# A change to a kernel

A Trainium2 kernel in Tile for eight cores. Each change is traced through the code before it is run; then its result is given, and at the end why.

## The inputs

From the reference program:

~~~python
D_MODEL = 1024
BATCH = 1
SEQ = 512
DEPTH = 1
N_META = 16
HEAD_DIM = 64
N_HEADS = 8
N_KV_HEADS = 2
Q_PER_KV = N_HEADS // N_KV_HEADS
ATTN_W = N_HEADS * HEAD_DIM
KV_W = N_KV_HEADS * HEAD_DIM
F_GROUPS = 8
F_GROUP_DIM = 64
F_W = F_GROUPS * F_GROUP_DIM
MIX_W = ATTN_W + F_W
IN_W = ATTN_W + 2 * KV_W + F_W
WINDOW = 128
BLOCK = 128
D_FF = 2816
ALIBI_MAX = 8.0
EPS = 1e-6
NEG = -1e30
kernel_name = "hybrid_swa_fnet_macaron_encoder"
_drawn_inputs = setup_float32
def setup_float32(seed: int = 0) -> dict:
    key = jax.random.key(0)
    ks = jax.random.split(key, 24)
    f32 = jnp.float32
    def nrm(k, shape, scale):
        return jax.random.normal(k, shape, f32) * scale
    def gain(k, n):
        return 1.0 + 0.05 * jax.random.normal(k, (n,), f32)
    return {
        "x": jax.random.normal(ks[0], (BATCH, SEQ, D_MODEL), f32),
        "meta_tokens": nrm(ks[1], (N_META, D_MODEL), 1.0),
        "ffn1_norm": gain(ks[2], D_MODEL),
        "ffn1_w_gate": nrm(ks[3], (D_MODEL, D_FF), D_MODEL ** -0.5),
        "ffn1_w_up": nrm(ks[4], (D_MODEL, D_FF), D_MODEL ** -0.5),
        "ffn1_w_down": nrm(ks[5], (D_FF, D_MODEL), D_FF ** -0.5),
        "mix_norm": gain(ks[6], D_MODEL),
        "w_in": nrm(ks[7], (D_MODEL, IN_W), D_MODEL ** -0.5),
        "q_norm": gain(ks[8], HEAD_DIM),
        "k_norm": gain(ks[9], HEAD_DIM),
        "sink": nrm(ks[10], (N_HEADS,), 0.5),
        "attn_out_norm": gain(ks[11], ATTN_W),
        "fourier_out_norm": gain(ks[12], F_W),
        "w_out": nrm(ks[13], (MIX_W, D_MODEL), MIX_W ** -0.5),
        "ffn2_norm": gain(ks[14], D_MODEL),
        "ffn2_w_gate": nrm(ks[15], (D_MODEL, D_FF), D_MODEL ** -0.5),
        "ffn2_w_up": nrm(ks[16], (D_MODEL, D_FF), D_MODEL ** -0.5),
        "ffn2_w_down": nrm(ks[17], (D_FF, D_MODEL), D_FF ** -0.5),
        "final_norm": gain(ks[18], D_MODEL),
    }
def setup_float32(seed=0):
    import zlib
    import numpy as np
    out = dict(_drawn_inputs(seed))
    spreads = {}
    factors = {'q_norm': 2.879, 'ffn2_norm': 3.946, 'sink': 5.015}
    for name, (base, spread) in spreads.items():
        noise = np.random.default_rng([zlib.crc32(name.encode()), seed]).standard_normal(out[name].shape)
        drawn = base * np.exp(spread * noise) if base else spread * noise
        out[name] = __import__('jax').numpy.asarray(drawn.astype(out[name].dtype))
    for name, factor in factors.items():
        out[name] = (out[name] * factor).astype(out[name].dtype)
    return out
def setup_inputs():
    return {k: jnp.asarray(v).astype(jnp.bfloat16) for k, v in setup_float32(0).items()}
~~~

## The kernel

This version passes the check below. Parts that the changes do not touch are left out, as marked.

~~~python
import math
import ml_dtypes
import numpy as np
import concourse.bass as bass
from concourse import mybir
BF = mybir.dt.bfloat16
F32 = mybir.dt.float32
AF = mybir.ActivationFunctionType
ALU = mybir.AluOpType
AX = mybir.AxisListType
G = [list(range(8))]
EPS = 1e-6
LNEXP = "natural_log_exp_and_others"
SILU = "silu_and_others"
L = 528
FT = [(0, 128), (128, 128), (256, 96)]
# ... lines 17 to 21 left out
        "ffn1_w_down": (ax, None),
        "ffn2_w_gate": (None, ax),
        "ffn2_w_up": (None, ax),
        "ffn2_w_down": (ax, None),
        "sink": (ax,),
    }
def _consts():
    bf = ml_dtypes.bfloat16
    c = {}
    q = np.arange(128)[:, None]
    s = np.arange(384)[None, :] - 128
    d = np.abs(q - s)
    c["band"] = np.where(d <= 128, -d.astype(np.float64), -1e30)
    m = np.arange(16)[None, :]
    c["meta0"] = -np.minimum(np.abs(16 + q - m), 128).astype(np.float64)
    c["metac"] = -128.0 * np.ones((128, 16))
    j = np.arange(64)
    ang = 2 * np.pi * np.outer(j, j) / 64
    cs = np.concatenate([np.cos(ang), np.sin(ang)], 1) / 8.0
    c["cs64"] = np.concatenate([np.zeros((64, 128)), cs], 0)
    off, cols = {}, []
    at = 0
    for k, v in c.items():
        off[k] = (at, at + v.shape[1])
        at += v.shape[1]
# ... lines 47 to 61 stand in the diff
ACT = mybir.EngineType.Activation
DVE = mybir.EngineType.DVE
SP = mybir.EngineType.SP
def kernel(tc, ins, outs):
    nc = tc.nc
    cst_np, off, dr_np, dm_np, pair_np, slope_np = _consts()
    id_d = nc.inline_tensor(np.eye(128).astype(ml_dtypes.bfloat16), name="identc")
    cst_d = nc.inline_tensor(cst_np, name="cst")
    dr_d = nc.inline_tensor(dr_np, name="dftr")
    dm_d = nc.inline_tensor(dm_np, name="dftm")
    pair_d = nc.inline_tensor(pair_np, name="pairm")
    slope_d = nc.inline_tensor(slope_np, name="slopes")
    pid = nc.partition_id()
    def mm(out, lhsT, rhs, start, stop):
        return nc.tensor.matmul(out, lhsT, rhs, start=start, stop=stop, skip_group_check=True)
    def after(ins_, dep):
        tc.add_manual_dep(ins_.ins, dep.ins.name,
                          mybir.DependencyInfo(mybir.DependencyClass.Sync, mybir.DependencyReason.DATA), reason="load order")
    with tc.sbuf_pool(name="sb", bufs=1) as sb, tc.psum_pool(name="ps", bufs=8) as pp, \
            tc.manual_schedule(engines={PE, ACT, DVE, SP}):
        def T(name, shape, dt=BF, tag=None):
            return sb.tile(shape, dt, name=name, tag=tag or name)
        def R(name, shape, dt=BF, bufs=2):
            return sb.tile(shape, dt, name=name, tag=name, bufs=bufs)
        def PS(shape=(128, 512), dt=F32):
            return pp.tile(list(shape), dt, name="ps", tag="ps")
        def bc(ap, i, n):
            ap = ap.unsqueeze(i)
            sh = list(ap.shape)
            sh[i] = n
            return ap.to_broadcast(sh)
        ident = T("ident", [128, 128])
        cst = T("cst_s", [128, cst_np.shape[1]])
        xs = [T(f"xs{i}", [128, 1024], tag=f"big{i}") for i in range(4)]
# ... lines 96 to 102 stand in the diff
        wi = T("wi", [128, 8, 1280])
        wo = T("wo", [128, 8, 1024])
# ... lines 105 to 112 stand in the diff
        xo = T("xo", [66, 1024])
        x = ins["x"]
        nc.scalar.dma_start(out=ident[:], in_=id_d[:, :])
        nc.scalar.dma_start(out=g1r[:], in_=ins["ffn1_norm"].rearrange("(k p) -> k p", p=128))
        for i in range(4):
            nc.sync.dma_start(out=xs[i][:], in_=x[0, i * 128:(i + 1) * 128, :])
            if i == 0:
                nc.sync.dma_start(out=xm[:], in_=ins["meta_tokens"][:, :])
        wgv = ins["ffn1_w_gate"].rearrange("(k p) f -> p k f", p=128)
        wuv = ins["ffn1_w_up"].rearrange("(k p) f -> p k f", p=128)
# ... lines 123 to 129 stand in the diff
            for h in range(2):
                nc.gpsimd.dma_start(out=gr[16 + i:17 + i, h * 64:(h + 1) * 64], in_=ins[nm].rearrange("(o p) -> o p", o=1))
        nc.gpsimd.dma_start(out=gr[18:26, 0:64], in_=ins["attn_out_norm"].rearrange("(k p) -> k p", p=64))
        nc.gpsimd.dma_start(out=gr[18:26, 64:128], in_=ins["fourier_out_norm"].rearrange("(k p) -> k p", p=64))
# ... lines 134 to 139 stand in the diff
        wiv = ins["w_in"].rearrange("(k p) f -> p k f", p=128)
        for k in range(0, 8, 2):
            nc.sync.dma_start(out=wi[:, k:k + 2, :], in_=wiv[:, k:k + 2, :])
        wov = ins["w_out"].rearrange("(h r p) f -> h p r f", h=2, p=64)
        wg2v = ins["ffn2_w_gate"].rearrange("(k p) f -> p k f", p=128)
        wu2v = ins["ffn2_w_up"].rearrange("(k p) f -> p k f", p=128)
        fn = ins["final_norm"]
        def C(name, p0=0, p1=128):
            a, b = off[name]
            return cst[p0:p1, a:b]
        ones = T("ones", [128, 128])
        nc.vector.memset(ones[:], 1.0)
        zz = T("zz", [128, 512])
        nc.vector.memset(zz[:], 0.0)
        blk = T("blk", [128, 128])
        nc.vector.memset(blk[:], 0.0)
        nc.vector.memset(blk[0:64, 0:64], 1.0)
        nc.vector.memset(blk[64:128, 64:128], 1.0)
        epsc = T("epsc", [128, 1], F32)
        nc.vector.memset(epsc[:], EPS)
        eps4 = T("eps4", [128, 1], F32)
        nc.vector.memset(eps4[:], 4 * EPS)
        zero1 = T("zero1", [128, 1], F32)
        nc.vector.memset(zero1[:], 0.0)
# ... lines 164 to 176 stand in the diff
        rb4 = T("rb4", [128, 64], F32)
        rc4r = T("rc4r", [128, 8, 64], F32)
# ... lines 179 to 184 stand in the diff
            nc.scalar.activation(out, t, AF.Exp, scale=-0.5)
        pw = PS()
        for _ in range(5):
            mm(pw[:], zz[:, 0:128], zz[:], True, True)
        xT = T("xT", [128, 8, 528])
        ptx = [PS((128, 2, 512), BF) for _ in range(4)]
        pmeta = PS((128, 15, 16))
        rs = T("rs", [128, 5], F32)
        sqs = T("sqs", [128, 1024])
        sqv = T("sqv", [128, 1024])
        pg = PS((128, 8), BF)
        nc.tensor.transpose(pg[:], g1r[:], ident[0:8, 0:8])
        g1f = T("g1f", [128, 8], F32)
        nc.vector.tensor_copy(g1f[:], pg[:])
        for i in range(4):
            for dt in range(8):
                nc.tensor.transpose(ptx[dt // 2][:, dt % 2, i * 128:(i + 1) * 128], xs[i][:, dt * 128:(dt + 1) * 128], ident[:])
            if i in (0, 2):
                nc.scalar.activation(sqs[:], xs[i][:], AF.Square, accum_out=ss[:, i:i + 1])
            if i == 1:
                nc.vector.scalar_tensor_tensor(sqv[:], xs[i][:], 1.0, xs[i][:], ALU.mult, ALU.mult, accum_out=ss[:, i:i + 1])
                for dt in range(8):
                    mm(pmeta[:, 6 + dt, :], xm[:, dt * 128:(dt + 1) * 128], ident[0:16, 0:16], dt == 0, True)
                nc.vector.tensor_tensor(xT[:, :, 512:528], pmeta[:, 6:14, :], bc(g1f[:], 2, 16), ALU.mult)
        for dt in range(8):
            if dt % 2 == 0:
                nc.vector.tensor_scalar(xT[:, dt, 0:512], ptx[dt // 2][:, dt % 2, :], g1f[:, dt:dt + 1], None, ALU.mult)
            else:
                nc.scalar.mul(xT[:, dt, 0:512], ptx[dt // 2][:, dt % 2, :], g1f[:, dt:dt + 1])
        nc.scalar.activation(sqs[0:16, :], xm[:], AF.Square, accum_out=ss[0:16, 4:5])
        nc.vector.scalar_tensor_tensor(sqv[:], xs[3][:], 1.0, xs[3][:], ALU.mult, ALU.mult, accum_out=ss[:, 3:4])
        rsqrt_act(rs[:], ss[:], 1.0 / 1024, epsc[:])
        dg = T("dg", [128, 4, 128])
        dgm = T("dgm", [16, 16])
        for i in range(4):
            nc.vector.tensor_scalar(dg[:, i, :], ident[:], rs[:, i:i + 1], None, ALU.mult)
        nc.vector.tensor_scalar(dgm[:], ident[0:16, 0:16], rs[0:16, 4:5], None, ALU.mult)
        rb = T("rb", [128, 528], F32)
        a1 = T("a1", [128, 3, 528])
        def glu(f, tg, tu, rbap, dst, view):
            o, n = FT[f]
            t1 = R("t1", [128, 512], F32)
            sl = R("sl", [128, 512])
            u1 = R("u1", [128, 512])
            nc.vector.tensor_tensor(view(t1[0:n, :]), view(tg[0:n, :]), rbap(n), ALU.mult)
            nc.scalar.activation(sl[0:n, :], t1[0:n, :], AF.Silu)
            nc.vector.tensor_tensor(view(u1[0:n, :]), view(tu[0:n, :]), rbap(n), ALU.mult)
            nc.vector.tensor_tensor(dst, u1[0:n, :], sl[0:n, :], ALU.mult)
        idv = lambda ap: ap
        gu = []
        for f in range(3):
            gu.append((PS(), PS()))
        def gup(f, k, w, rhs, meta=False):
            o, n = FT[f]
            for gi in range(2):
                mm(gu[f][gi][0:n, :], w[gi][:, k, o:o + n], rhs, k == 0, k == 7)
                if meta:
                    mm(pmeta[0:n, gi * 3 + f, :], w[gi][:, k, o:o + n], xT[:, k, 512:528], False, k == 7)
        for k in range(4):
            for f in range(3):
                gup(f, k, (wg, wu), xT[:, k, 0:512], True)
        for k in range(4, 8):
            gup(0, k, (wg, wu), xT[:, k, 0:512], True)
            if k == 4:
                prb = PS()
                for i in range(4):
                    mm(prb[:, i * 128:(i + 1) * 128], ones[:], dg[:, i, :], True, True)
                mm(pmeta[:, 14, :], ones[0:16, :], dgm[:], False, True)
                nc.scalar.copy(rb[:, 0:512], prb[:])
# ... lines 254 to 273 stand in the diff
        nc.vector.tensor_copy(gT[:], pgr[:])
        g2c, gmix = gT[:, 8:16], gT[:, 18:26]
        gk = gT[:, 17:18]
        gm5 = T("gm5", [128, 8], F32)
        nc.vector.tensor_scalar(gm5[:], gT[:, 0:8], 0.5, None, ALU.mult)
        gq8 = T("gq8", [128, 1], F32)
        nc.vector.tensor_scalar(gq8[:], gT[:, 16:17], 0.125, None, ALU.mult)
        idn2 = T("idn2", [128, 128])
# ... lines 282 to 290 stand in the diff
                s_ = sem.pop()
                inc = cc.remote_dma_broadcast_einops(out, in_, remote_sem=s_, **kw)
                cc.wait_inc(s_, inc, acquire=[acq])
            pdm = PS((128, 8, 16))
            pd = {}
            def down1(j, fs):
# ... lines 297 to 303 stand in the diff
            for j in range(8):
                if j < 4:
                    down1(j, (2,))
                else:
                    pd[j] = PS()
# ... lines 309 to 343 stand in the diff
                        po_, c0 = (pqk, t) if t < 5 else (pfv, (t + 4) % 5 if t > 5 else 4)
                        if po_ is which:
                            mm(po_[:, c0, :], wi[:, k, 128 * t:128 * t + 128], h1g[:, k, :],
                               k == 0 and t in (0, 5), k == 7)
# ... lines 348 to 391 stand in the diff
            gate2 = cc.last_trigger
            l2 = nc.sync.dma_start(out=wo[0:64, 4:8, :], in_=wov[0, :, 4:8, :])
            after(l2, gate2)
            nc.sync.dma_start(out=wo[64:128, 4:8, :], in_=wov[1, :, 4:8, :])
# ... lines 396 to 412 stand in the diff
                s_ps = PS()
                c0 = 128 if b == 0 else 0
                ba, _ = off["band"]
                mm(s_ps[:, 17:17 + 128 * nb], slopeI[:], cst[:, ba + c0:ba + c0 + 128 * nb], True, False)
                mm(s_ps[:, 0:16], slopeI[:], C("meta0" if b == 0 else "metac"), False, False)
                mm(s_ps[:, 16:17], ones[0:1, :], sinkb[:], False, True)
                sps.append(s_ps)
            pv = PS((128, 5, 64), BF)
# ... lines 421 to 455 stand in the diff
                qT = rcQ[:, 0, b * 128:(b + 1) * 128]
# ... lines 457 to 501 stand in the diff
            for f, (o, n) in enumerate(FT):
# ... lines 503 to 510 stand in the diff
            lt = T("lt", [128, 64], F32)
            mx = T("mx", [128, 8, 64])
            h2T = T("h2T", [128, 8, 64], F32)
            h2b = T("h2b", [128, 8, 64])
            sq4 = T("sq4", [128, 8, 64])
            nc.vector.tensor_tensor(sq3[:, 0:4], rc3[:, 0:4], rc3[:, 0:4], ALU.mult)
            nc.scalar.activation(sq3[:, 4:8], rc3[:, 4:8], AF.Square)
            nc.vector.tensor_tensor(mg[:], rc3[:], bc(gmix, 2, 64), ALU.mult)
# ... lines 519 to 524 stand in the diff
            po2 = [PS((128, 4, 64)) for _ in range(2)]
            for hb in range(2):
                for rr in range(2):
                    for d in range(4):
                        dt = hb * 4 + d
                        for r in range(rr * 4, rr * 4 + 4):
# ... lines 531 to 537 stand in the diff
            pn4 = PS((128, 64))
            for dt in range(8):
                mm(pn4[:], ones[:], sq4[:, dt, :], dt == 0, dt == 7)
# ... lines 541 to 604 stand in the diff
~~~

## The check

Each version is built for the chip and then run in the instruction-level simulator with its race detector on. The run must end, and the outputs must be finite and agree with the reference within bounds. A version can fail by a data race, a semaphore race, a deadlock, NaN or inf, wrong values, a read of memory that it has not written, or a refusal by the build. The simulator fills memory that was never written with NaN and refuses most reads of bytes that still belong to an earlier tile. Tile gives a tile its slot at its first write; tiles of one tag take their slots in the order in which the code first writes them, while other ready work may be reordered; a deadlock over slots is found when the kernel is built.

## Change 1, to the kernel above

~~~diff
--- before.py
+++ after.py
@@ -47,15 +47,14 @@
         cols.append(v)
     cst = np.concatenate(cols, 1).astype(bf)
     l = np.arange(L)
-    k = np.arange(16, L)
+    k = np.arange(1, 265)
     th = 2 * np.pi * ((np.outer(l, k)) % L) / L
     dft = np.stack([np.cos(th), -np.sin(th)], 1) / math.sqrt(L)
-    dr = dft[16:].reshape(4, 128, 2, 512).transpose(1, 0, 2, 3)
+    dr = dft[16:].reshape(4, 128, 2, 264).transpose(1, 0, 2, 3)
     dm = dft[:16]
     pair = np.zeros((128, 128), np.float32)
     for p in range(128):
-        pair[p, p % 64] = 1
-        pair[p, p % 64 + 64] = 1
+        pair[p, p % 32::32] = 1
     slope = np.stack([np.eye(128) * 2.0 ** (-(h + 1)) for h in range(8)])
     return cst, off, np.ascontiguousarray(dr).astype(bf), np.ascontiguousarray(dm).astype(bf), pair, slope.astype(bf)
 PE = mybir.EngineType.PE
@@ -96,7 +95,7 @@
         xm = T("xm", [16, 1024])
         g1r = T("g1r", [8, 128])
         gr = T("gr", [26, 128])
-        gf = T("gf", [128, 512])
+        gf = T("gf", [128, 256])
         wg = T("wg", [128, 8, 352])
         wu = T("wu", [128, 8, 352])
         wd = T("wd", [128, 3, 1024])
@@ -105,8 +104,8 @@
         wg2 = T("wg2", [128, 8, 352])
         wu2 = T("wu2", [128, 8, 352])
         wd2 = T("wd2", [128, 3, 1024])
-        dft = T("dft", [128, 4, 2, 512])
-        dftm = T("dftm_s", [16, 2, 512])
+        dft = T("dft", [128, 4, 2, 264])
+        dftm = T("dftm_s", [16, 2, 264])
         pair = T("pair_s", [128, 128], F32)
         slopeI = T("slopeI", [128, 128])
         sinkb = T("sinkb", [1, 1])
@@ -123,7 +122,6 @@
         for k in range(0, 8, 2):
             nc.sync.dma_start(out=wg[:, k:k + 2, :], in_=wgv[:, k:k + 2, :])
             nc.sync.dma_start(out=wu[:, k:k + 2, :], in_=wuv[:, k:k + 2, :])
-        nc.gpsimd.dma_start(out=cst[:], in_=cst_d[:, :])
         nc.gpsimd.dma_start(out=gr[0:8, :], in_=ins["mix_norm"].rearrange("(k p) -> k p", p=128))
         nc.gpsimd.dma_start(out=gr[8:16, :], in_=ins["ffn2_norm"].rearrange("(k p) -> k p", p=128))
         for i, nm in enumerate(("q_norm", "k_norm")):
@@ -134,6 +132,7 @@
         nc.gpsimd.dma_start(out=sinkb[:], in_=ins["sink"][0:1].rearrange("(p o) -> p o", o=1))
         nc.gpsimd.dma_start(out=xo[0:64, :], in_=x[0, bass.ds(pid * 64, 64), :])
         nc.gpsimd.dma_start(out=xo[64:66, :], in_=ins["meta_tokens"][bass.ds(pid * 2, 2), :])
+        nc.gpsimd.dma_start(out=cst[:], in_=cst_d[:, :])
         nc.gpsimd.dma_start(out=slopeI[:], in_=slope_d[bass.ds(pid, 1), :, :].rearrange("o p f -> (o p) f"))
         for f, (o, n) in enumerate(FT):
             nc.sync.dma_start(out=wd[0:n, f, :], in_=ins["ffn1_w_down"][o:o + n, :])
@@ -164,13 +163,15 @@
         ss = T("ss", [128, 5], F32)
         nc.vector.memset(ss[:], 1.0)
         nc.scalar.preload_act_table_set(LNEXP)
-        st1 = [T(f"st1_{q}", [128, 8, 2, 66]) for q in range(4)]
-        rc1 = [T(f"rc1_{q}", [128, 8, 132]) for q in range(4)]
+        st1 = [T(f"st1_{q}", [128, 8, 2, 64]) for q in range(4)]
+        rc1 = [T(f"rc1_{q}", [128, 8, 128]) for q in range(4)]
+        stm = T("stm", [128, 8, 8, 2])
+        rcm = T("rcm", [128, 8, 16])
         stF = T("stF", [128, 8, 66])
         stQ = T("stQ", [64, 8, 2, 66])
         rcF = T("rcF", [128, 528])
         rcQ = T("rcQ", [64, 2, 528])
-        st3 = T("st3", [128, 8, 64])
+        st3 = T("st3", [128, 512])
         rc3 = T("rc3", [128, 8, 64])
         h2g = T("h2g", [128, 8, 64])
         rc4 = [T(f"rc4_{i}", [128, 8, 256]) for i in range(2)]
@@ -179,6 +180,10 @@
         rc5 = [T(f"rc5_{hh}", [128, 8, 256]) for hh in range(2)]
         fin = [T(f"fin{hh}", [128, 256]) for hh in range(2)]
         rc6 = [T(f"rc6_{hh}", [128, 8, 256]) for hh in range(2)]
+        def warm(n, w=256):
+            pw_ = PS()
+            for _ in range(n):
+                mm(pw_[:, 0:w], zz[:, 0:128], zz[:, 0:w], True, True)
         def rsqrt_act(out, in_, scale, eps_ap, tmp=None):
             t = out if tmp is None else tmp
             nc.scalar.activation(t, in_, AF.Ln, bias=eps_ap, scale=scale)
@@ -254,20 +259,21 @@
                 nc.vector.tensor_copy(rb[:, 512:528], pmeta[:, 14, :])
                 nc.scalar.preload_act_table_set(SILU)
         glu(0, gu[0][0], gu[0][1], lambda n: rb[0:n, 0:512], a1[:, 0, 0:512], idv)
-        for f in (1, 2):
-            for k in range(4, 8):
-                gup(f, k, (wg, wu), xT[:, k, 0:512], True)
-            glu(f, gu[f][0], gu[f][1], lambda n: rb[0:n, 0:512], a1[0:FT[f][1], f, 0:512], idv)
         slm = T("slm", [128, 3, 16])
         t1m = T("t1m", [128, 3, 16], F32)
         u1m = T("u1m", [128, 3, 16])
-        for (f0, f1, n) in ((0, 2, 128), (2, 3, 96)):
+        def glu_meta(f0, f1, n):
             rbm = bc(rb[0:n, 512:528], 1, f1 - f0)
             nc.vector.tensor_tensor(t1m[0:n, f0:f1, :], pmeta[0:n, f0:f1, :], rbm, ALU.mult)
             nc.scalar.activation(slm[0:n, f0:f1, :], t1m[0:n, f0:f1, :], AF.Silu)
             nc.vector.tensor_tensor(u1m[0:n, f0:f1, :], pmeta[0:n, 3 + f0:3 + f1, :], rbm, ALU.mult)
             nc.vector.tensor_tensor(a1[0:n, f0:f1, 512:528], u1m[0:n, f0:f1, :], slm[0:n, f0:f1, :], ALU.mult)
-        nc.scalar.preload_act_table_set(LNEXP)
+        for f in (1, 2):
+            for k in range(4, 8):
+                gup(f, k, (wg, wu), xT[:, k, 0:512], True)
+            glu(f, gu[f][0], gu[f][1], lambda n: rb[0:n, 0:512], a1[0:FT[f][1], f, 0:512], idv)
+        glu_meta(0, 2, 128)
+        glu_meta(2, 3, 96)
         pgr = PS((128, 26), BF)
         nc.tensor.transpose(pgr[:], gr[:], ident[0:26, 0:26])
         gT = T("gT", [128, 26], F32)
@@ -282,9 +288,9 @@
         nc.vector.tensor_scalar(idn2[:], ident[:], 2.0, None, ALU.mult)
         with tc.collective(
             replica_groups=G,
-            shared_outs=[t[:] for t in rc1] + [rcF[:], rcQ[:], rc3[:]] + [t[:] for t in rc4] + [rc4r[:]]
+            shared_outs=[t[:] for t in rc1] + [rcm[:], rcF[:], rcQ[:], rc3[:]] + [t[:] for t in rc4] + [rc4r[:]]
             + [t[:] for t in rc5] + [t[:] for t in rc6],
-            sems=18,
+            sems=24,
         ) as cc:
             sem = list(cc.sems)
             def a2a(out, in_, acq, **kw):
@@ -297,7 +303,6 @@
                 for f in fs:
                     o, n = FT[f]
                     mm(pd[j][:], wd[0:n, f, j * 128:(j + 1) * 128], a1[0:n, f, 0:512], f == 0, f == 2)
-                    mm(pdm[:, j, :], wd[0:n, f, j * 128:(j + 1) * 128], a1[0:n, f, 512:528], f == 0 and j == 0, f == 2)
             for j in range(4):
                 pd[j] = PS()
                 down1(j, (0, 1))
@@ -309,35 +314,44 @@
                     down1(j, (0, 1, 2))
                 q, jj = j // 2, j % 2
                 cp = nc.vector.tensor_copy if jj == 0 else nc.scalar.copy
-                cp(st1[q][:, :, jj, 0:64], pd[j][:].rearrange("p (s t) -> p s t", s=8))
-                cp(st1[q][:, :, jj, 64:66], pdm[:, j, :].rearrange("p (s t) -> p s t", s=8))
+                cp(st1[q][:, :, jj, :], pd[j][:].rearrange("p (s t) -> p s t", s=8))
                 if jj == 1:
                     a2a(rc1[q][:], st1[q][:].rearrange("p s a t -> p s (a t)"), rc1[q][:], rearrange="R p S f -> S p R f")
+                if j == 3:
+                    for j2 in range(8):
+                        for f, (o, n) in enumerate(FT):
+                            mm(pdm[:, j2, :], wd[0:n, f, j2 * 128:(j2 + 1) * 128], a1[0:n, f, 512:528], f == 0 and j2 == 0, f == 2)
+                    nc.vector.tensor_copy(stm[:], pdm[:].rearrange("p d (s t) -> p s d t", s=8))
+                    a2a(rcm[:], stm[:].rearrange("p s d t -> p s (d t)"), rcm[:], rearrange="R p S f -> S p R f")
+            nc.scalar.preload_act_table_set(LNEXP)
             gate1 = cc.last_trigger
-            l1 = [nc.sync.dma_start(out=dft[:, 2 * i:2 * i + 2], in_=dr_d[:, 2 * i:2 * i + 2, :, :]) for i in range(2)]
-            after(l1[0], gate1)
+            l1 = nc.sync.dma_start(out=dft[:], in_=dr_d[:, :, :, :])
+            after(l1, gate1)
             nc.sync.dma_start(out=dftm[:], in_=dm_d[:, :, :])
             nc.sync.dma_start(out=wo[0:64, 0:4, :], in_=wov[0, :, 0:4, :])
             nc.sync.dma_start(out=wo[64:128, 0:4, :], in_=wov[1, :, 0:4, :])
-            h1T = T("h1T", [128, 8, 66], F32)
+            h1T = T("h1T", [128, 8, 64], F32)
             h1g = T("h1g", [128, 8, 66])
             sq1 = T("sq1", [128, 8, 66])
-            ph = [PS((128, 4, 66)) for _ in range(2)]
+            ph = [PS((128, 2, 64)) for _ in range(4)]
+            phm = PS((128, 8, 2))
             pqk = PS((128, 5, 66))
             pfv = PS((128, 5, 66))
             pn = PS((128, 66))
-            def resid(q):
+            def evac1(js, ts, src):
+                n = ts.stop - ts.start
+                nc.vector.tensor_tensor(h1g[:, js, ts], src, bc(gm5[:, js], 2, n), ALU.mult)
+                nc.scalar.activation(sq1[:, js, ts], src, AF.Square, scale=0.5)
+            for q in range(4):
                 for jj in range(2):
                     j = 2 * q + jj
-                    mm(ph[q // 2][:, j % 4, :], xo[:, j * 128:(j + 1) * 128], idn2[0:66, 0:66], j % 4 == 0, False)
+                    mm(ph[q][:, jj, :], xo[0:64, j * 128:(j + 1) * 128], idn2[0:64, 0:64], jj == 0, False)
+            for j in range(8):
+                mm(phm[:, j, :], xo[64:66, j * 128:(j + 1) * 128], idn2[64:66, 64:66], j == 0, False)
             def reduce1(q):
-                pq_ = ph[q // 2]
-                c0 = (q % 2) * 2
                 for r in range(8):
-                    mm(pq_[:, c0:c0 + 2, :], ident[:], rc1[q][:, r, :], False, r == 7)
-                js = slice(2 * q, 2 * q + 2)
-                nc.vector.tensor_tensor(h1g[:, js, :], pq_[:, c0:c0 + 2, :], bc(gm5[:, js], 2, 66), ALU.mult)
-                nc.scalar.activation(sq1[:, js, :], pq_[:, c0:c0 + 2, :], AF.Square, scale=0.5)
+                    mm(ph[q][:], ident[:], rc1[q][:, r, :], False, r == 7)
+                evac1(slice(2 * q, 2 * q + 2), slice(0, 64), ph[q][:])
             def proj(q, which):
                 for k in (2 * q, 2 * q + 1):
                     for t in range(10):
@@ -348,44 +362,52 @@
             def stats(q):
                 for k in (2 * q, 2 * q + 1):
                     mm(pn[:], ones[:], sq1[:, k, :], k == 0, k == 7)
-            for q in range(4):
-                resid(q)
             reduce1(0)
-            for q in range(1, 4):
-                reduce1(q)
-                proj(q - 1, pqk)
-                proj(q - 1, pfv)
-                stats(q - 1)
+            reduce1(1)
+            for r in range(8):
+                mm(phm[:], ident[:], rcm[:, r, :], False, r == 7)
+            evac1(slice(0, 8), slice(64, 66), phm[:])
+            proj(0, pqk)
+            proj(0, pfv)
+            stats(0)
+            reduce1(2)
+            proj(1, pqk)
+            proj(1, pfv)
+            stats(1)
+            reduce1(3)
+            proj(2, pqk)
+            proj(2, pfv)
+            stats(2)
+            stats(3)
             proj(3, pqk)
-            stats(3)
             proj(3, pfv)
             zq = T("zq", [128, 5, 66])
             sk = T("sk", [128, 5, 66], F32)
             rb1 = T("rb1", [128, 66], F32)
             wq = T("wq", [128, 66])
+            rsqrt_act(rb1[:], pn[:], 1.0 / 1024, epsc[:])
+            nc.vector.tensor_scalar(wq[:], pn[:], 64 * EPS / 1024, 64 * EPS * EPS, ALU.mult, ALU.add)
             nc.scalar.activation(zq[:], pqk[:], AF.Square)
-            nc.vector.tensor_scalar(wq[:], pn[:], 64 * EPS / 1024, 64 * EPS * EPS, ALU.mult, ALU.add)
             pz = PS((128, 5, 66))
             mm(pz[:], ident[:], bc(wq[:], 1, 5), True, False)
             mm(pz[:], blk[:], zq[:], False, True)
-            rsqrt_act(rb1[:], pn[:], 1.0 / 1024, epsc[:])
+            hps = [slice(0, 64), slice(64, 128)]
             fview = stF[:].rearrange("p (i h) t -> p h i t", h=2)
             for h in range(2):
-                hp = slice(64 * h, 64 * h + 64)
-                nc.vector.tensor_tensor(fview[64:128, h], pfv[hp, 0:4, :], bc(rb1[hp, :], 1, 4), ALU.mult)
-                nc.vector.tensor_tensor(stF[0:64, 4 * h:4 * h + 4, :], pfv[hp, 4:5, :].to_broadcast([64, 4, 66]),
-                                        bc(rb1[hp, :], 1, 4), ALU.mult)
+                nc.vector.tensor_tensor(stF[0:64, 4 * h, :], pfv[hps[h], 4, :], rb1[hps[h], :], ALU.mult)
+                nc.gpsimd.tensor_copy(stF[0:64, 4 * h + 1:4 * h + 4, :], bc(stF[0:64, 4 * h, :], 1, 3))
+            for h in range(2):
+                nc.vector.tensor_tensor(fview[64:128, h], pfv[hps[h], 0:4, :], bc(rb1[hps[h], :], 1, 4), ALU.mult)
             a2a_ = dict(rearrange="R p S t -> S p (R t)")
             a2a(rcF[:, 0:512], stF[:, :, 0:64], rcF[:, 0:512], **a2a_)
             a2a(rcF[:, 512:528], stF[:, :, 64:66], rcF[:, 512:528], **a2a_)
             rsqrt_act(sk[:], pz[:], 1.0 / 64, zero1[:])
             qview = stQ[:].rearrange("p (i h) a t -> p h i a t", h=2)
             for h in range(2):
-                hp = slice(64 * h, 64 * h + 64)
-                nc.vector.scalar_tensor_tensor(qview[:, h, :, 0, :], pqk[hp, 0:4, :], gq8[hp, :], sk[hp, 0:4, :], ALU.mult, ALU.mult)
-                nc.vector.scalar_tensor_tensor(
-                    stQ[:, 4 * h:4 * h + 4, 1, :], pqk[hp, 4:5, :].to_broadcast([64, 4, 66]), gk[hp, :],
-                    sk[hp, 4:5, :].to_broadcast([64, 4, 66]), ALU.mult, ALU.mult)
+                nc.vector.scalar_tensor_tensor(stQ[:, 4 * h, 1, :], pqk[hps[h], 4, :], gk[hps[h], :], sk[hps[h], 4, :], ALU.mult, ALU.mult)
+                nc.scalar.copy(stQ[:, 4 * h + 1:4 * h + 4, 1, :], bc(stQ[:, 4 * h, 1, :], 1, 3))
+            for h in range(2):
+                nc.vector.scalar_tensor_tensor(qview[:, h, :, 0, :], pqk[hps[h], 0:4, :], gq8[hps[h], :], sk[hps[h], 0:4, :], ALU.mult, ALU.mult)
             a2b_ = dict(rearrange="R p S a t -> S p a (R t)")
             a2a(rcQ[:, :, 0:512], stQ[:, :, :, 0:64], rcQ[:, :, 0:512], **a2b_)
             a2a(rcQ[:, :, 512:528], stQ[:, :, :, 64:66], rcQ[:, :, 512:528], **a2b_)
@@ -396,17 +418,18 @@
             for k in range(0, 8, 4):
                 nc.sync.dma_start(out=wg2[:, k:k + 4, :], in_=wg2v[:, k:k + 4, :])
                 nc.sync.dma_start(out=wu2[:, k:k + 4, :], in_=wu2v[:, k:k + 4, :])
-            for hb in range(2):
-                nc.scalar.activation(h1T[:, hb * 4:hb * 4 + 4, :], ph[hb][:], AF.Copy, scale=0.5)
-            va = T("va", [128, 4, 128])
-            vm = T("vm", [17, 128])
-            nc.vector.memset(va[:, :, 64:128], 1.0)
-            nc.vector.memset(vm[:, 0:64], 0.0)
-            nc.vector.memset(vm[:, 64:128], 1.0)
+            for q in range(4):
+                nc.scalar.activation(h1T[:, 2 * q:2 * q + 2, :], ph[q][:], AF.Copy, scale=0.5)
+            va = T("va", [128, 4, 64])
+            vm = T("vm", [17, 64])
+            nc.vector.memset(vm[:], 0.0)
             fg = T("fg", [128, 4, 128])
             fgm = T("fgm", [16, 128])
             nmx = T("nmx", [128, 4], F32)
+            den = T("den", [128, 4], F32)
+            rden = T("rden", [128, 4], F32)
             kr = [(max(0, b - 1), min(4, b + 2)) for b in range(4)]
+            warm(6)
             sps = []
             for b in range(4):
                 nb = kr[b][1] - kr[b][0]
@@ -421,35 +444,18 @@
             for c in range(4):
                 nc.tensor.transpose(pv[:, c, :], rcF[0:64, c * 128:(c + 1) * 128], ident[0:64, 0:64])
             nc.tensor.transpose(pv[0:16, 4, :], rcF[0:64, 512:528], ident[0:64, 0:64])
-            nc.vector.tensor_copy(va[:, :, 0:64], pv[:, 0:4, :])
-            nc.vector.tensor_copy(vm[0:16, 0:64], pv[0:16, 4, :])
+            nc.vector.tensor_copy(va[:], pv[:, 0:4, :])
+            nc.vector.tensor_copy(vm[0:16, :], pv[0:16, 4, :])
             pf = PS((128, 4, 128))
             for c in range(4):
                 mm(pf[:, c, :], rcF[64:128, c * 128:(c + 1) * 128], C("cs64", 64, 128), True, True)
-            nc.scalar.copy(fg[:], pf[:])
             pfm = PS((16, 128))
             mm(pfm[:], rcF[64:128, 512:528], C("cs64", 64, 128), True, True)
+            nc.scalar.copy(fg[:], pf[:])
             nc.scalar.copy(fgm[:], pfm[:])
-            py = PS()
-            dq = []
-            for c in range(4):
-                for a in range(2):
-                    dq.append((fg[:, c, a * 64:(a + 1) * 64], dft[:, c, a, :]))
-            for a in range(2):
-                dq.append((fgm[:, a * 64:(a + 1) * 64], dftm[:, a, :]))
-            ndft = [0]
-            def dftmm(n):
-                for _ in range(n):
-                    i = ndft[0]
-                    if i < 10:
-                        mm(py[64:128, :], dq[i][0], dq[i][1], i == 0, i == 9)
-                    ndft[0] += 1
-                    if ndft[0] == 10:
-                        nc.scalar.copy(st3[64:128, :, :], py[64:128, :].rearrange("p (s t) -> p s t", s=8))
             P = [T(f"P{b}", [128, 401]) for b in range(4)]
             PT = [T(f"PT{b}", [128, 4, 128]) for b in range(4)]
-            rden = T("rden", [64, 512], F32)
-            def smax(b):
+            def scores(b):
                 k0, k1 = kr[b]
                 nb = k1 - k0
                 s_ps = sps[b]
@@ -457,45 +463,56 @@
                 mm(s_ps[:, 17:17 + 128 * nb], qT, rcQ[:, 1, 128 * k0:128 * k1], False, True)
                 mm(s_ps[:, 0:16], qT, rcQ[:, 1, 512:528], False, True)
                 w = 17 + 128 * nb
-                nc.vector.tensor_reduce(nmx[:, b:b + 1], s_ps[:, 0:w], AX.X, ALU.max, negate=True)
-                nc.scalar.activation(P[b][:, 0:w], s_ps[:, 0:w], AF.Exp, bias=nmx[:, b:b + 1])
+                bb = slice(b, b + 1)
+                nc.vector.tensor_reduce(nmx[:, bb], s_ps[:, 0:w], AX.X, ALU.max, negate=True)
+                nc.scalar.activation(P[b][:, 0:w], s_ps[:, 0:w], AF.Exp, bias=nmx[:, bb], accum_out=den[:, bb])
+            def norm(b):
+                w = 17 + 128 * (kr[b][1] - kr[b][0])
+                bb = slice(b, b + 1)
+                nc.vector.reciprocal(rden[:, bb], den[:, bb])
+                nc.vector.tensor_scalar(P[b][:, 0:w], P[b][:, 0:w], rden[:, bb], None, ALU.mult)
             def ptr(b):
-                k0, k1 = kr[b]
-                nb = k1 - k0
+                nb = kr[b][1] - kr[b][0]
                 pt = PS((128, 4, 128), BF)
+                nc.tensor.transpose(pt[:, 0, :], P[b][:, 0:128], ident[:])
                 for c in range(nb):
-                    nc.tensor.transpose(pt[:, c, :], P[b][:, 17 + c * 128:17 + (c + 1) * 128], ident[:])
-                nc.tensor.transpose(pt[0:17, 3, :], P[b][:, 0:17], ident[:])
-                nc.vector.tensor_copy(PT[b][:, 0:nb, :], pt[:, 0:nb, :])
-                nc.scalar.copy(PT[b][0:17, 3, :], pt[0:17, 3, :])
+                    nc.tensor.transpose(pt[:, 1 + c, :], P[b][:, 17 + c * 128:17 + (c + 1) * 128], ident[:])
+                (nc.vector.tensor_copy if b % 2 else nc.scalar.copy)(PT[b][:, 0:nb + 1, :], pt[:, 0:nb + 1, :])
             def pvm(b):
                 k0, k1 = kr[b]
-                nb = k1 - k0
-                cs = slice(b * 128, (b + 1) * 128)
-                for c in range(nb):
-                    mm(po[:, cs], va[:, k0 + c, :], PT[b][:, c, :], c == 0, False)
-                mm(po[:, cs], vm[:], PT[b][0:17, 3, :], False, True)
-                nc.vector.reciprocal(rden[:, cs], po[64:128, cs])
-                nc.vector.tensor_tensor(st3[0:64, 2 * b:2 * b + 2, :], po[0:64, cs].rearrange("p (s t) -> p s t", s=2),
-                                        rden[:, cs].rearrange("p (s t) -> p s t", s=2), ALU.mult)
-            dftmm(3)
+                po = PS((64, 128))
+                for c in range(k1 - k0):
+                    mm(po[:], va[:, k0 + c, :], PT[b][:, 1 + c, :], c == 0, False)
+                mm(po[:], vm[:], PT[b][0:17, 0, :], False, True)
+                (nc.vector.tensor_copy if b % 2 else nc.scalar.copy)(st3[0:64, b * 128:(b + 1) * 128], po[:])
+            def dft_mm(a, py_):
+                for c in range(4):
+                    mm(py_[64:128, :], fg[:, c, a * 64:(a + 1) * 64], dft[:, c, a, :], c == 0, False)
+                mm(py_[64:128, :], fgm[:, a * 64:(a + 1) * 64], dftm[:, a, :], False, True)
             for b in range(4):
-                smax(b)
-            po = PS()
-            dftmm(1)
+                scores(b)
+            norm(0)
+            pB = PS((128, 264))
+            dft_mm(1, pB)
+            yb = T("yb", [128, 264], F32)
             ptr(0)
-            dftmm(1)
+            norm(1)
+            nc.scalar.copy(yb[64:128, :], pB[64:128, :])
+            pA = PS((128, 264))
+            dft_mm(0, pA)
             ptr(1)
+            norm(2)
             pvm(0)
-            dftmm(1)
             ptr(2)
+            norm(3)
             pvm(1)
-            dftmm(2)
             ptr(3)
+            nc.vector.tensor_tensor(st3[64:128, 0:249], pA[64:128, 15:264], yb[64:128, 15:264], ALU.add)
+            nc.vector.tensor_tensor(st3[64:128, 511:248:-1], pA[64:128, 0:263], yb[64:128, 0:263], ALU.subtract)
             pvm(2)
-            dftmm(2)
             pvm(3)
-            a2a(rc3[:], st3[:], rc3[:], rearrange="R p S f -> S p R f")
+            warm(6)
+            a2a(rc3[:], st3[:].rearrange("p (s t) -> p s t", s=8), rc3[:], rearrange="R p S f -> S p R f")
             gate3 = cc.last_trigger
             l3 = nc.sync.dma_start(out=wd2[0:128, 0, :], in_=ins["ffn2_w_down"][0:128, :])
             after(l3, gate3)
@@ -503,8 +520,8 @@
                 if f:
                     nc.sync.dma_start(out=wd2[0:n, f, :], in_=ins["ffn2_w_down"][o:o + n, :])
             nc.sync.dma_start(out=pair[:], in_=pair_d[:, :])
-            for c in range(2):
-                nc.sync.dma_start(out=gf[c * 64:(c + 1) * 64, :], in_=fn[c * 512:(c + 1) * 512].rearrange("(o f) -> o f", o=1).to_broadcast([64, 512]))
+            for c in range(4):
+                nc.sync.dma_start(out=gf[c * 32:(c + 1) * 32, :], in_=fn[c * 256:(c + 1) * 256].rearrange("(o f) -> o f", o=1).to_broadcast([32, 256]))
             sq3 = T("sq3", [128, 8, 64])
             mg = T("mg", [128, 8, 64])
             rb3 = T("rb3", [128, 64])
@@ -519,6 +536,7 @@
             pn3 = PS((128, 64))
             for r in range(8):
                 mm(pn3[:], blk[:], sq3[:, r, :], r == 0, r == 7)
+            warm(4)
             rsqrt_act(rb3[:], pn3[:], 1.0 / 512, epsc[:], lt[:])
             for hb in range(2):
                 nc.vector.tensor_tensor(mx[:, hb * 4:hb * 4 + 4], mg[:, hb * 4:hb * 4 + 4], bc(rb3[:], 1, 4), ALU.mult)
@@ -531,7 +549,7 @@
                             mm(po2[hb][:, d, :], wo[:, r, dt * 128:(dt + 1) * 128], mx[:, r, :], r == 0 and d == 0, r == 7)
             for hb in range(2):
                 hs = slice(hb * 4, hb * 4 + 4)
-                nc.vector.tensor_tensor(h2T[:, hs], po2[hb][:], h1T[:, hs, 0:64], ALU.add)
+                nc.vector.tensor_tensor(h2T[:, hs], po2[hb][:], h1T[:, hs, :], ALU.add)
                 nc.vector.tensor_tensor(h2g[:, hs], h2T[:, hs], bc(g2c[:, hs], 2, 64), ALU.mult)
                 nc.scalar.activation(sq4[:, hs], h2T[:, hs], AF.Square)
                 a2a(rc4[hb][:], h2g[:, hs].rearrange("p a t -> p (a t)"), rc4[hb][:], repeat="R p f -> S p R f")
@@ -541,64 +559,106 @@
             rsqrt_act(rb4[:], pn4[:], 1.0 / 1024, epsc[:], lt[:])
             a2a(rc4r[:], rb4[:], rc4r[:], repeat="R p f -> S p R f")
             nc.scalar.preload_act_table_set(SILU)
-            nc.scalar.copy(h2b[:], h2T[:])
-            pr = PS()
-            mm(pr[:], ident[:], zz[:], True, False)
-            for dt in range(8):
-                c = dt // 4
-                mm(pr[c * 64:(c + 1) * 64, (dt % 4) * 128:(dt % 4 + 1) * 128], h2b[:, dt, :], idn2[:], False, False)
-            a2 = T("a2", [128, 3, 512])
-            jv = lambda ap: ap.rearrange("p (j r q) -> p j r q", j=4, r=8)
-            rhs4 = lambda k: rc4[k // 4][:, :, (k % 4) * 64:(k % 4 + 1) * 64].rearrange("p r (j q) -> p j r q", j=4)
-            rb4v = lambda n: rc4r[0:n].rearrange("p r (j q) -> p j r q", j=4)
-            for f in range(3):
-                gu[f] = (PS(), PS())
-            for k in range(4):
-                for f in range(3):
-                    gup(f, k, (wg2, wu2), rhs4(k))
-            for f in range(3):
-                for k in range(4, 8):
-                    gup(f, k, (wg2, wu2), rhs4(k))
-                glu(f, gu[f][0], gu[f][1], rb4v, a2[0:FT[f][1], f, :], jv)
-            nc.scalar.preload_act_table_set(LNEXP)
+            nc.vector.tensor_copy(h2b[:], h2T[:])
+            warm(10)
+            a2 = T("a2", [128, 2, 3, 256])
+            rbc = T("rbc", [128, 2, 256], F32)
+            res = [T(f"res{h}", [128, 256]) for h in range(2)]
+            h2k = T("h2k", [64, 1024])
+            st5 = [[T(f"st5_{h}{j}", [128, 2, 512], tag=f"big{h * 2 + j}") for j in range(2)] for h in range(2)]
+            gh = {}
+            def rhs4(k, h):
+                return rc4[k // 4][:, :, (k % 4) * 64 + h * 32:(k % 4) * 64 + h * 32 + 32].rearrange("p r (j q) -> p j r q", j=2)
+            def gup2(h, f, ks):
+                if (h, f) not in gh:
+                    gh[h, f] = PS((128, 2, 256))
+                o, n = FT[f]
+                for k in ks:
+                    for gi, w in enumerate((wg2, wu2)):
+                        mm(gh[h, f][0:n, gi, :], w[:, k, o:o + n], rhs4(k, h), k == 0 and gi == 0, k == 7)
+            def glu2(h, f):
+                n = FT[f][1]
+                t2 = R("t2", [128, 2, 256], F32)
+                sl = R("sl2", [128, 256])
+                nc.vector.tensor_tensor(t2[0:n], gh[h, f][0:n], bc(rbc[0:n, h, :], 1, 2), ALU.mult)
+                nc.scalar.activation(sl[0:n, :], t2[0:n, 0, :], AF.Silu)
+                nc.vector.tensor_tensor(a2[0:n, h, f, :], t2[0:n, 1, :], sl[0:n, :], ALU.mult)
             pd2 = {}
-            st5 = [[T(f"st5_{c}{hh}", [128, 4, 256], tag=f"big{c * 2 + hh}") for hh in range(2)] for c in range(2)]
-            def down2(c, hh, jp, fs):
-                if (c, hh, jp) not in pd2:
-                    pd2[c, hh, jp] = PS((128, 2, 256))
+            def down2(h, c, j, fs):
+                if (h, c, j) not in pd2:
+                    pd2[h, c, j] = PS()
                 for f in fs:
                     o, n = FT[f]
-                    for j2 in range(2):
-                        j = jp * 2 + j2
-                        mm(pd2[c, hh, jp][:, j2, :], a2[0:n, f, j * 128:(j + 1) * 128],
-                           wd2[0:n, f, c * 512 + hh * 256:c * 512 + (hh + 1) * 256], f == 0 and j2 == 0, f == 2)
+                    mm(pd2[h, c, j][:], a2[0:n, h, f, j * 128:(j + 1) * 128], wd2[0:n, f, c * 512:(c + 1) * 512], f == 0, f == 2)
+            def evac2(h, c, j, eng):
+                (nc.vector.tensor_copy if eng else nc.scalar.copy)(st5[h][c][:, j, :], pd2[h, c, j][:])
+            def send2(h, c):
+                for cc_ in range(2):
+                    c4 = c * 2 + cc_
+                    a2a(rc5[h][c4 * 32:(c4 + 1) * 32], st5[h][c][:, :, cc_ * 256:(cc_ + 1) * 256], rc5[h][c4 * 32:(c4 + 1) * 32],
+                        rearrange="R (S q) j n -> S (j q) R n", sizes={"q": 16, "j": 2})
+            pr = {}
+            def reduce2(h):
+                pr[h] = PS((128, 256))
+                mm(pr[h][:], ident[:], res[h][:], True, False)
+                for r in range(8):
+                    mm(pr[h][:], ident[:], rc5[h][:, r, :], False, r == 7)
+            def final(h):
+                scr2 = T(f"scr2{h}", [128, 256])
+                ssf = T(f"ssf{h}", [128, 1], F32)
+                rf = T(f"rf{h}", [128, 1], F32)
+                pq = PS((128, 1))
+                nc.scalar.activation(scr2[:], pr[h][:], AF.Square, accum_out=ssf[:])
+                mm(pq[:], pair[:], ssf[:], True, True)
+                rsqrt_act(rf[:], pq[:], 1.0 / 1024, eps4[:])
+                nc.vector.scalar_tensor_tensor(fin[h][:], pr[h][:], rf[:], gf[:], ALU.mult, ALU.mult)
+                a2a(rc6[h][:], fin[h][:], rc6[h][:], repeat="R p f -> S p R f")
+            ov = outs[0][0].rearrange("(r h t) (c n) -> h c t r n", r=8, h=2, c=4)
+            def store(h):
+                for c in range(4):
+                    nc.sync.dma_start(out=ov[h, c], in_=rc6[h][c * 32:(c + 1) * 32, :, :])
+            for f in range(3):
+                gup2(0, f, range(4))
+            for h in range(2):
+                nc.vector.tensor_copy(rbc[:, h, :].rearrange("p (j r q) -> p j r q", j=2, r=8),
+                                      rc4r[:, :, h * 32:(h + 1) * 32].rearrange("p r (j q) -> p j r q", j=2))
+            for f in range(3):
+                gup2(0, f, range(4, 8))
+                glu2(0, f)
+            pht = PS((64, 1024), BF)
+            for dt in range(8):
+                nc.tensor.transpose(pht[:, dt * 128:(dt + 1) * 128], h2b[:, dt, :], ident[:])
+            gup2(1, 0, range(8))
+            nc.vector.tensor_scalar(h2k[:], pht[:], 2.0, None, ALU.mult)
+            for h in range(2):
+                for c in range(4):
+                    nc.sync.dma_start(out=res[h][c * 32:(c + 1) * 32, :], in_=h2k[h * 32:(h + 1) * 32, c * 256:(c + 1) * 256])
+            glu2(1, 0)
             for c in range(2):
-                for jp in range(2):
-                    down2(c, 0, jp, (0, 1))
-            for hh in range(2):
-                for c in range(2):
-                    for jp in range(2):
-                        down2(c, hh, jp, (2,) if hh == 0 else (0, 1, 2))
-                        (nc.vector.tensor_copy if jp == 0 else nc.scalar.copy)(st5[c][hh][:, jp * 2:jp * 2 + 2, :], pd2[c, hh, jp][:])
-                    a2a(rc5[hh][c * 64:(c + 1) * 64], st5[c][hh][:], rc5[hh][c * 64:(c + 1) * 64],
-                        rearrange="R (S q) j n -> S (j q) R n", sizes={"q": 16, "j": 4})
-            scr2 = T("scr2", [128, 1024], tag="sqs")
-            ssf = T("ssf", [128, 2], F32)
-            pq = PS((128, 1))
-            for hh in range(2):
-                ns = slice(hh * 256, hh * 256 + 256)
-                for r in range(8):
-                    mm(pr[:, ns], ident[:], rc5[hh][:, r, :], False, r == 7)
-                nc.scalar.activation(scr2[:, ns], pr[:, ns], AF.Square, accum_out=ssf[:, hh:hh + 1])
-            for hh in range(2):
-                mm(pq[:], pair[:], ssf[:, hh:hh + 1], hh == 0, hh == 1)
-            rf = T("rf", [128, 1], F32)
-            rsqrt_act(rf[:], pq[:], 1.0 / 1024, eps4[:])
-            for hh in range(2):
-                ns = slice(hh * 256, hh * 256 + 256)
-                nc.vector.scalar_tensor_tensor(fin[hh][:], pr[:, ns], rf[:], gf[:, ns], ALU.mult, ALU.mult)
-                a2a(rc6[hh][:], fin[hh][:], rc6[hh][:], repeat="R p f -> S p R f")
-        ov = outs[0][0].rearrange("(r t) (c n) -> c t r n", r=8, c=2)
-        for hh in range(2):
-            for c in range(2):
-                nc.sync.dma_start(out=ov[c][:, :, hh * 256:(hh + 1) * 256], in_=rc6[hh][c * 64:(c + 1) * 64, :, :])
+                for j in range(2):
+                    down2(0, c, j, (0, 1, 2))
+                    evac2(0, c, j, j == 0)
+                send2(0, c)
+            gup2(1, 1, range(8))
+            glu2(1, 1)
+            gup2(1, 2, range(8))
+            glu2(1, 2)
+            nc.scalar.preload_act_table_set(LNEXP)
+            down2(1, 0, 0, (0, 1))
+            down2(1, 0, 1, (0, 1))
+            reduce2(0)
+            down2(1, 0, 0, (2,))
+            evac2(1, 0, 0, True)
+            down2(1, 0, 1, (2,))
+            evac2(1, 0, 1, False)
+            send2(1, 0)
+            final(0)
+            store(0)
+            down2(1, 1, 0, (0, 1, 2))
+            evac2(1, 1, 0, True)
+            down2(1, 1, 1, (0, 1, 2))
+            evac2(1, 1, 1, False)
+            send2(1, 1)
+            reduce2(1)
+            final(1)
+            store(1)
~~~

### Trace

1. Hunks in diff order.
 - `_consts`: `k` covers 1..264, `dr` and `dm` have 264 columns, and `pair` sums over `p % 32`.
 - Tiles `gf`, `dft`, `dftm` shrink. The `cst` load moves later on the gpsimd queue.
 - `st1`/`rc1` carry 64 tokens; `stm`/`rcm` carry the meta tokens; `st3` becomes flat; `warm` is added.
 - `glu_meta` and the LNEXP preload move. The collective gets `rcm` and `sems=24`.
 - First down projection: `pdm` at `j == 3`. Residual: `ph` is four banks, plus `phm`.
 - `stF`/`stQ` are built once per head and replicated by gpsimd and ACT.
 - Attention: the softmax denominator comes from `accum_out`, `PT` is reordered, and the DFT is half width with a mirrored write.
 - FFN2 is split in two token halves `h`, with new `gh`, `pd2`, `st5`, `res`, `pr`, `rc5`, `rc6` layouts and store.

2. Does the half DFT cover all 512 outputs? Column i is frequency i+1. The first write, `st3[64:128, 0:249]`, takes 15..263, that is k=16..264: 249 values. The second, `511:248:-1`, covers positions 511..249: 263 values from columns 0..262. Position 511 is k=527 = 528-1, column 0; position 249 is k=265 = 528-263, column 262. 249+263 = 512. The cosine sum is even in k and the `-np.sin` sum is odd, so A+B and A-B are right. One input is PSUM (`pA`) and the other SBUF (`yb`), so the one-PSUM-input limit is kept. `yb`, `pA` and the output all start at partition 64. A step of -1 fits the access-pattern form; the slice syntax itself rests on the builder, and nothing printed rejects it.

3. DFT tables: `dft[16:]` has 512 rows, reshaped to (4,128,2,264), matching `dft`; `dftm` is [16,2,264]. `pB` and `pA` use 264*4 = 1056 bytes, one bank each. `dft_mm` starts at c=0 and ends with `fgm`; each bank has one group, so the values close.

4. Meta part of the first down projection. `pdm` is now written with `f == 0 and j2 == 0` as the only start. For j2=1, f=0 the bits of its columns are clear, so it overwrites, then f=1,2 add. This is the shared-bank idiom the Trainium skill gives for PSUM. The `stm` copy is `p d (s t) -> p s d t`, [128,8,8,2]; each destination gets 16 values d,t, and `rcm[:, r, :]` matches `phm` (8,2). Closed.

5. Residual of meta: `xo[64:66, ...]` with `idn2[64:66, 64:66]`, both starting at row 64, K=2; the diagonal holds 2.0. Only j=0 starts. Could a row-64 matmul collide in one bank with another row tile? The neighbours write `ph[3]`, a different bank. The next writers of `phm` are the K=128 `rcm` sums, which run in another tiling mode than the K=2 matmuls. These sums span the full array. Closed.

6. PSUM slots around here. `pd` and `pdm` are freed by copies. Then ph×4, `phm`, `pqk`, `pfv`, `pn` is exactly 8. `pz` is a ninth. Who frees a slot? `phm` is read only by `evac1`, before `proj(0)`; `h1T` now has 64 tokens and reads only `ph`. So `pz` obtains that slot. `warm(6)` next can take `pn`, read by `rb1` and `wq` earlier in ACT and DVE order. The four `s_ps` can take `pz`, `pqk`, `pfv` or `ph`, released by ACT/DVE operations that do not need the later PE work: `stF`, `sk`, `stQ`, `h1T`. No cycle.

7. Bands of columns: `evac1` for q writes `h1g[:, 2q:2q+2, 0:64]`, and for meta writes `[:, 0:8, 64:66]`. `proj(0)` follows the meta evacuation, so all 66 columns are written. `stats` goes 0,1,2,3, with start at k=0 and stop at 7.

8. `stF`: h=0 writes group 0, then `nc.gpsimd.tensor_copy` fills 1..3 from [64,3,66]; h=1 writes 4 and fills 5..7. Both operands are SBUF, legal for GpSimd. Partitions 64:128 come from `fview`. `stQ[:, 4h, 1]` is copied by ACT the same way. The sends read the tiles after them, and Tile orders those dependencies. Activation tables: Silu of `glu_meta` precedes the moved LNEXP preload, and `evac1`'s Square is after it. Closed.

9. Semaphores: rc1 4, rcm 1, rcF 2, rcQ 2, rc3 1, rc4 2, rc4r 1, rc5 8, rc6 2 = 23 pops. `sems=24` leaves one over. Could one be reused? Each `pop` is distinct, so no. No list underflow.

10. Softmax. b=0: w = 273, b=1: 401, b=3: 273. `P[b][:, 0:128]` lies inside the written range; chunks run to 17+128*nb. `den` is fp32 and includes the sink column; `vm` row 16 is zero and rows 0:16 are copied after the memset. `PT` index 0 holds meta rows 0..16, indices 1..nb the blocks; `pt` writes indices 0..nb fully on 128 rows before the copy. `va` without ones matches `po` (64,128). Banks: four `s_ps`, `pv`, `pf`, `pfm`, `pB`, then `pt`, where exps and copies have freed earlier ones. ACT does the `PT0` copy before `yb`; PE has `dft_mm(1)` before `ptr(0)`, so the two form no cycle. `pA` holds until DVE's two adds, while `pt`, `po` rotate. Closed.

11. FFN2 halves. `rhs4` gives columns (j 2, r 8, q 16) for tokens h*32+j*16+q; `rbc` uses the same order. `gh` starts only at k=0, gi=0; gi=1 finds clear bits. 2*256*4 = 2 KiB, one bank. `a2[..., j*128:...]` makes partition (r q), and the send `R (S q) j n -> S (j q) R n` lands token j*16+q at partition c4*32+t. `res` loads `h2k[h*32:...]`, c*256 at c*32: the same layout. 2*h2 from `pht` at scale 2.0 agrees with `eps4`.

12. Order in the tail: `gup2`, `glu2`, `down2(0,...)`, `send2(0)` on every core precede `reduce2(0)`, so no cross-core cycle. `down2(1,0,*)` start flags at f=0 and stop at f=2 are in separate banks from `pr[0]`; the interruption does no harm. Live banks there: two `pd2`, `pr`, `pq`, plus expiring `gh`. `st5` reuses `big0..3` of 2 KiB, whose `xs` readers are long past. `final` sums four partitions through `pair` (p%32), `gf` has four 32-row groups, and the store view `(r h t) (c n)` with t=32 matches `rc6` slices [32,8,256].

13. SBUF: `dft` saves 3968 bytes, `rden` 2032, and `dftm` 992; `t2`, `rbc`, `h2k`, `yb`, `res`, `scr2` add about 11 KiB. Growth net is small and the full total cannot be formed from the printed lines.

14. Weighing: no fault was followed to an end. The riskiest new access is the reversed write `st3[64:128, 511:248:-1]`, closed by its count 263 against `0:263`; its acceptance and the spare 24th semaphore rest on the builder. The slot cycle at `pz` closes on `evac1` freeing `phm`. The forecast is a pass.

Verdict before the run: it passes the check (chance of passing: 77 in 100).

### Result

The version was refused by the build.

~~~text
ValueError: Not enough space for pool "sb" with 210.34375 kb per partition, max_allocated=0 in MemoryType.SB. There was 207.8740234375 kb per partition left
Pool allocated at kernel.py:93
~~~

## Trying a fix

The message says that pool "sb" asks for 210.34375 kb per partition and that 207.8740234375 kb were left, so about 2.47 kb are missing. `R` gives each name its own tag with two buffers. In `glu2` the change adds `R("t2", [128, 2, 256], F32)`, 2048 bytes twice, and `R("sl2", [128, 256])`, 512 bytes twice: 5 kb. The rings `t1` (2048 bytes twice) and `sl` (1024 bytes twice) of `glu` remain, although `glu` now has no caller after the first feed-forward. The former code ran both feed-forwards through them. Trace step 13 lists growth without weighing it against a limit. A repair has to supply 2.47 kb; retagging `rbc` and `h2k` would also do, but these two lines restore the sharing that the change lost.

~~~diff
--- before.py
+++ after.py
@@ -579,6 +579,6 @@
             def glu2(h, f):
                 n = FT[f][1]
-                t2 = R("t2", [128, 2, 256], F32)
-                sl = R("sl2", [128, 256])
+                t2 = R("t1", [128, 2, 256], F32)
+                sl = R("sl", [128, 256])
                 nc.vector.tensor_tensor(t2[0:n], gh[h, f][0:n], bc(rbc[0:n, h, :], 1, 2), ALU.mult)
                 nc.scalar.activation(sl[0:n, :], t2[0:n, 0, :], AF.Silu)
~~~

The `t1` slot already has 2048 bytes and the `sl` slot 1024, so neither ring grows and the pool falls by 5 kb to about 205.34 kb, under 207.87. The last readers of the old ring tiles come long before `glu2`, so no new cycle arises. The larger risk is a fault that the refusal hid: the slice `511:248:-1`, the spare semaphore, or the PSUM slot order. These lower the odds more than the patch does. Chance of passing: 75 in 100.

The patched version passed the check.

The run confirms that the pool now fits and that the faults feared in the forecast, such as the slice `511:248:-1`, do not show; the patched version was not run on a chip. The patch cures the fault for the check, as it really lowers the demand. It gives up only separate slots for the two feed-forward blocks. Moving `rbc` and `h2k` to older tags is untested.

## Why change 1 failed

The rule is that in an SBUF pool without `offset=` every tag holds its slots for the whole life of the pool, each sized to its largest tile and padded to 32 bytes, and the sum has to fit the partition. The Trainium skill's SBUF page gives about 208 KiB usable. Before the change the same sum was 211,168 bytes, 1,695 under the limit; the change frees 8,704 and adds 12,928. The patched version needs 210,272 bytes, and Tile orders the reuse.

On a chip. The build refuses this version, so no program exists and nothing reaches a chip.

The trace in hindsight. Step 13 went wrong: "Growth net is small and the full total cannot be formed from the printed lines." The total can be formed. Only the lines 17 to 21 are left out, among the weight layouts; every tile stands in the listing or in the diff. With padding the tiles sum to 215,392 bytes, against roughly 208 KiB.

The step's own list was also short. Its "about 11 KiB" for `t2`, `rbc`, `h2k`, `yb`, `res` and `scr2` is right (11,296 bytes), but it leaves out `sl2` (1,024), `stm` and `rcm` (512), and `den` and the second `ssf` and `rf` (96). Its three savings, 6,992 bytes, miss `gf`, `va`, `vm`, `st1`, `rc1` and `h1T`, and padding makes the `rden` saving 2,016. Even those partial numbers give growth of more than 4 KiB, so "net is small" had no support without the base total. Step 14 then named no space risk at all.

The 23 semaphore pops in step 9 and the index counts in step 2 recount correctly.

To carry over. When a change adds or enlarges tags in a nearly full SBUF pool, add up every tag in bytes, slots and 32-byte padding included, and compare the sum with the limit. Scratch tags whose last use has passed, such as `t1` and `sl` here, can be shared instead.
